# Output-projection tail: source and gating of the last squares for the post-norm, and placement of one Vector weight split

A Trainium2 kernel in raw Bass, reviewed for correctness before it was run.

## The reference

~~~python
import math
import jax
import jax.numpy as jnp
from jax import lax
import numpy as np
D_MODEL = 2048
BATCH = 1
SEQ = 512
DEPTH = 2
CHUNK = 64
N_MEM = 256
N_EVEN = (DEPTH + 1) // 2
N_ODD = DEPTH // 2
EPS = 1e-6
A_HEADS = 8
A_HEAD_DIM = 128
A_WIDTH = A_HEADS * A_HEAD_DIM
A_CONV = 4
B_HEADS = 8
B_QK_DIM = 64
B_QK_WIDTH = B_HEADS * 2 * B_QK_DIM
B_V_DIM = 2 * B_QK_DIM
B_WIDTH = B_HEADS * B_V_DIM
Q_BLOCK = 128
ROPE_THETA = 10000.0
C_WIDTH = D_MODEL
C_CONV = 3
M_HEADS = 4
M_HEAD_DIM = 128
M_WIDTH = M_HEADS * M_HEAD_DIM
AB_SIZES = (3 * A_WIDTH, A_WIDTH, A_HEADS, A_HEADS, B_QK_WIDTH, B_QK_WIDTH, B_WIDTH, B_WIDTH)
AB_IN = 4 * A_WIDTH + 2 * A_HEADS + 2 * B_QK_WIDTH + 2 * B_WIDTH
AB_OUT = A_WIDTH + B_WIDTH
kernel_name = 'hybrid_gdn_diffattn_shortconv_trunk'
def rms_norm(x, gain):
    xf = x.astype(jnp.float32)
    y = xf * lax.rsqrt(jnp.mean(xf * xf, axis=-1, keepdims=True) + EPS)
    return (y * gain.astype(jnp.float32)).astype(x.dtype)
def l2_normalize(x):
    xf = x.astype(jnp.float32)
    return (xf * lax.rsqrt(jnp.sum(xf * xf, axis=-1, keepdims=True) + EPS)).astype(x.dtype)
def split_sizes(t, sizes):
    return jnp.split(t, np.cumsum(sizes)[:-1].tolist(), axis=-1)
def causal_depthwise_conv(u, w):
    k = w.shape[0]
    return lax.conv_general_dilated(u, w[:, None, :].astype(u.dtype), window_strides=(1,),
                                    padding=[(k - 1, 0)], dimension_numbers=('NWC', 'WIO', 'NWC'),
                                    feature_group_count=u.shape[-1])
def rope_tables(seq, dim):
    inv_freq = ROPE_THETA ** (-jnp.arange(0, dim, 2, dtype=jnp.float32) / dim)
    ang = jnp.arange(seq, dtype=jnp.float32)[:, None] * inv_freq[None, :]
    return jnp.cos(ang), jnp.sin(ang)
def apply_rope(t, cos, sin):
    tf = t.astype(jnp.float32)
    t1, t2 = jnp.split(tf, 2, axis=-1)
    c = cos[None, :, None, None, :]
    s = sin[None, :, None, None, :]
    return jnp.concatenate([t1 * c - t2 * s, t2 * c + t1 * s], axis=-1).astype(t.dtype)
def lambda_init(layer):
    return 0.8 - 0.6 * math.exp(-0.3 * layer)
def gated_delta_rule(q, k, v, g, beta):
    bsz, seq, heads, dk = q.shape
    dv = v.shape[-1]
    n = seq // CHUNK
    f32 = jnp.float32
    def chunks(t):
        t = t.astype(f32).reshape((bsz, n, CHUNK, heads) + t.shape[3:])
        return jnp.moveaxis(t, 3, 1)
    q = chunks(q) * (dk ** -0.5)
    k = chunks(k)
    v = chunks(v)
    g = chunks(g)
    beta = chunks(beta)
    decay = jnp.cumsum(g, axis=-1)
    tril = jnp.tril(jnp.ones((CHUNK, CHUNK), dtype=bool))
    strict = jnp.tril(jnp.ones((CHUNK, CHUNK), dtype=bool), -1)
    diff = decay[..., :, None] - decay[..., None, :]
    gamma = jnp.where(tril, jnp.exp(jnp.where(tril, diff, 0.0)), 0.0)
    k_beta = k * beta[..., None]
    n_mat = jnp.where(strict, jnp.einsum('bhnid,bhnjd->bhnij', k_beta, k) * gamma, 0.0)
    eye = jnp.eye(CHUNK, dtype=f32)
    rhs = jnp.concatenate([v * beta[..., None], k_beta * jnp.exp(decay)[..., None]], axis=-1)
    sol = lax.linalg.triangular_solve(eye + n_mat, rhs, left_side=True, lower=True, unit_diagonal=True)
    u, w = sol[..., :dv], sol[..., dv:]
    qk = jnp.where(tril, jnp.einsum('bhnid,bhnjd->bhnij', q, k) * gamma, 0.0)
    q_dec = q * jnp.exp(decay)[..., None]
    k_dec = k * jnp.exp(decay[..., -1:] - decay)[..., None]
    chunk_decay = jnp.exp(decay[..., -1])
    def step(state, xs):
        qk_i, qd_i, kd_i, u_i, w_i, cd_i = xs
        v_new = u_i - jnp.einsum('bhcd,bhde->bhce', w_i, state)
        o = jnp.einsum('bhcd,bhde->bhce', qd_i, state) + jnp.einsum('bhij,bhje->bhie', qk_i, v_new)
        state = state * cd_i[..., None, None] + jnp.einsum('bhcd,bhce->bhde', kd_i, v_new)
        return state, o
    xs = tuple(jnp.moveaxis(t, 2, 0) for t in (qk, q_dec, k_dec, u, w, chunk_decay))
    state0 = jnp.zeros((bsz, heads, dk, dv), f32)
    _, o = lax.scan(step, state0, xs)
    return jnp.transpose(o, (1, 0, 3, 2, 4)).reshape(bsz, seq, heads, dv)
def differential_attention(q, k, v, lam):
    bsz, seq = q.shape[:2]
    nqb = seq // Q_BLOCK
    scale = B_QK_DIM ** -0.5
    qb = jnp.transpose(q.reshape(bsz, nqb, Q_BLOCK, B_HEADS, 2, B_QK_DIM), (1, 0, 3, 4, 2, 5))
    kt = jnp.transpose(k, (0, 2, 3, 1, 4))
    vt = jnp.transpose(v, (0, 2, 1, 3)).astype(jnp.float32)
    key_chunk = jnp.arange(seq) // CHUNK
    def one_block(args):
        blk, q_blk = args
        s = jnp.einsum('bhmqd,bhmkd->bhmqk', q_blk, kt, preferred_element_type=jnp.float32) * scale
        q_chunk = (blk * Q_BLOCK + jnp.arange(Q_BLOCK)) // CHUNK
        allowed = key_chunk[None, :] <= q_chunk[:, None]
        p = jax.nn.softmax(jnp.where(allowed, s, -jnp.inf), axis=-1)
        a = p[:, :, 0] - lam * p[:, :, 1]
        return jnp.einsum('bhqk,bhkd->bhqd', a, vt)
    o = lax.map(one_block, (jnp.arange(nqb), qb))
    return jnp.transpose(o, (1, 0, 3, 2, 4)).reshape(bsz, seq, B_HEADS, B_V_DIM)
def ab_mixer(h, w_in, conv_w, a_log, dt_bias, a_norm, lam_params, b_norm, w_out, lam_init, cos, sin):
    bsz, seq, _ = h.shape
    qkv_a, z_a, b_a, g_a, q_b, k_b, v_b, z_b = split_sizes(h @ w_in, AB_SIZES)
    qkv_a = jax.nn.silu(causal_depthwise_conv(qkv_a, conv_w))
    q_a, k_a, v_a = jnp.split(qkv_a, 3, axis=-1)
    a_heads = lambda t: t.reshape(bsz, seq, A_HEADS, A_HEAD_DIM)
    q_a = l2_normalize(a_heads(q_a))
    k_a = l2_normalize(a_heads(k_a))
    beta = jax.nn.sigmoid(b_a.astype(jnp.float32))
    log_decay = -jnp.exp(a_log.astype(jnp.float32)) * jax.nn.softplus(g_a.astype(jnp.float32) + dt_bias.astype(jnp.float32))
    o_a = gated_delta_rule(q_a, k_a, a_heads(v_a), log_decay, beta).astype(h.dtype)
    y_a = rms_norm(o_a, a_norm) * jax.nn.silu(a_heads(z_a))
    q_b = apply_rope(q_b.reshape(bsz, seq, B_HEADS, 2, B_QK_DIM), cos, sin)
    k_b = apply_rope(k_b.reshape(bsz, seq, B_HEADS, 2, B_QK_DIM), cos, sin)
    lp = lam_params.astype(jnp.float32)
    lam = jnp.exp(jnp.sum(lp[0] * lp[1])) - jnp.exp(jnp.sum(lp[2] * lp[3])) + lam_init
    o_b = differential_attention(q_b, k_b, v_b.reshape(bsz, seq, B_HEADS, B_V_DIM), lam).astype(h.dtype)
    y_b = rms_norm(o_b, b_norm) * (1.0 - lam_init) * jax.nn.silu(z_b.reshape(bsz, seq, B_HEADS, B_V_DIM))
    y = jnp.concatenate([y_a.reshape(bsz, seq, A_WIDTH), y_b.reshape(bsz, seq, B_WIDTH)], axis=-1)
    return y @ w_out
def conv_mixer(h, w_in, conv_w, w_out):
    u, b_gate, c_gate, z = jnp.split(h @ w_in, 4, axis=-1)
    y = b_gate * causal_depthwise_conv(c_gate * u, conv_w)
    return (y * jax.nn.silu(z)) @ w_out
def memory_cross_attention(h, mem_h, w_q, w_kv, w_o):
    bsz, seq, _ = h.shape
    n_mem = mem_h.shape[1]
    q, z = jnp.split(h @ w_q, 2, axis=-1)
    k, v = jnp.split(mem_h @ w_kv, 2, axis=-1)
    q = q.reshape(bsz, seq, M_HEADS, M_HEAD_DIM)
    k = k.reshape(bsz, n_mem, M_HEADS, M_HEAD_DIM)
    v = v.reshape(bsz, n_mem, M_HEADS, M_HEAD_DIM)
    s = jnp.einsum('bshd,bmhd->bhsm', q, k, preferred_element_type=jnp.float32) * (M_HEAD_DIM ** -0.5)
    p = jax.nn.softmax(s, axis=-1)
    o = jnp.einsum('bhsm,bmhd->bshd', p.astype(v.dtype), v).reshape(bsz, seq, M_WIDTH)
    return (o * jax.nn.silu(z)) @ w_o
def setup_inputs(seed: int = 0) -> dict:
    key = jax.random.key(seed)
    ks = jax.random.split(key, 22)
    f32 = jnp.float32
    def normal(k, shape, scale):
        return jax.random.normal(k, shape, f32) * scale
    def gain(k, shape):
        return 1.0 + normal(k, shape, 0.05)
    dt = jnp.exp(jax.random.uniform(ks[10], (N_EVEN, A_HEADS), f32, math.log(1e-3), math.log(1e-1)))
    return {
        'x': normal(ks[0], (BATCH, SEQ, D_MODEL), 1.0),
        'mem': normal(ks[1], (BATCH, N_MEM, D_MODEL), 1.0),
        'norm_pre': gain(ks[2], (DEPTH, D_MODEL)),
        'norm_post': gain(ks[3], (DEPTH, D_MODEL)),
        'xattn_norm_pre': gain(ks[4], (DEPTH, D_MODEL)),
        'xattn_norm_post': gain(ks[5], (DEPTH, D_MODEL)),
        'mem_norm': gain(ks[6], (DEPTH, D_MODEL)),
        'ab_w_in': normal(ks[7], (N_EVEN, D_MODEL, AB_IN), D_MODEL ** -0.5),
        'a_conv': normal(ks[8], (N_EVEN, A_CONV, 3 * A_WIDTH), A_CONV ** -0.5),
        'a_A_log': jnp.log(jax.random.uniform(ks[9], (N_EVEN, A_HEADS), f32, 1.0, 16.0)),
        'a_dt_bias': jnp.log(jnp.expm1(dt)),
        'a_out_norm': gain(ks[11], (N_EVEN, A_HEAD_DIM)),
        'b_lambda': normal(ks[12], (N_EVEN, 4, B_QK_DIM), 0.1),
        'b_out_norm': gain(ks[13], (N_EVEN, B_V_DIM)),
        'ab_w_out': normal(ks[14], (N_EVEN, AB_OUT, D_MODEL), AB_OUT ** -0.5),
        'c_w_in': normal(ks[15], (N_ODD, D_MODEL, 4 * C_WIDTH), D_MODEL ** -0.5),
        'c_conv': normal(ks[16], (N_ODD, C_CONV, C_WIDTH), C_CONV ** -0.5),
        'c_w_out': normal(ks[17], (N_ODD, C_WIDTH, D_MODEL), C_WIDTH ** -0.5),
        'm_w_q': normal(ks[18], (DEPTH, D_MODEL, 2 * M_WIDTH), D_MODEL ** -0.5),
        'm_w_kv': normal(ks[19], (DEPTH, D_MODEL, 2 * M_WIDTH), D_MODEL ** -0.5),
        'm_w_o': normal(ks[20], (DEPTH, M_WIDTH, D_MODEL), M_WIDTH ** -0.5),
    }
def reference(x, mem, norm_pre, norm_post, xattn_norm_pre, xattn_norm_post, mem_norm,
              ab_w_in, a_conv, a_A_log, a_dt_bias, a_out_norm, b_lambda, b_out_norm, ab_w_out,
              c_w_in, c_conv, c_w_out, m_w_q, m_w_kv, m_w_o):
    cos, sin = rope_tables(x.shape[1], B_QK_DIM)
    for layer in range(DEPTH):
        h = rms_norm(x, norm_pre[layer])
        if layer % 2 == 0:
            e = layer // 2
            y = ab_mixer(h, ab_w_in[e], a_conv[e], a_A_log[e], a_dt_bias[e], a_out_norm[e],
                         b_lambda[e], b_out_norm[e], ab_w_out[e], lambda_init(layer), cos, sin)
        else:
            o = layer // 2
            y = conv_mixer(h, c_w_in[o], c_conv[o], c_w_out[o])
        x = x + rms_norm(y, norm_post[layer])
        h = rms_norm(x, xattn_norm_pre[layer])
        m = rms_norm(mem, mem_norm[layer])
        y = memory_cross_attention(h, m, m_w_q[layer], m_w_kv[layer], m_w_o[layer])
        x = x + rms_norm(y, xattn_norm_post[layer])
    return x
_drawn_inputs = setup_inputs
def setup_inputs(seed=0):
    import zlib
    import numpy as np
    out = dict(_drawn_inputs(seed))
    spreads = {}
    factors = {}
    for name, (base, spread) in spreads.items():
        noise = np.random.default_rng([zlib.crc32(name.encode()), seed]).standard_normal(out[name].shape)
        drawn = base * np.exp(spread * noise) if base else spread * noise
        out[name] = jnp.asarray(drawn.astype(out[name].dtype))
    for name, factor in factors.items():
        out[name] = (out[name] * factor).astype(out[name].dtype)
    return out
~~~

## The kernel before

This version passed the check below.

Parts that the change does not touch are left out, as marked.

~~~python
import concourse.bass as bass
import concourse.mybir as mybir
import math
from contextlib import ExitStack
import numpy as np
F32, F32R = mybir.dt.float32, mybir.dt.float32r
ALU, ACT, AX = mybir.AluOpType, mybir.ActivationFunctionType, mybir.AxisListType
P = 128
T, D, MEM = 512, 2048, 256
KT = D // P
TT = T // P
EPS = 1e-6
HEADS, HD = 8, 128
QK = 64
MH = 4
CH = 64
LAM_INIT = 0.8 - 0.6 * math.exp(0.0)
AB_B = 4 * 1024 + 2 * HEADS
RAW_SLOTS, SPLIT_SLOTS = 4, 4
CW = 4 * 256
NEG = -1e30
BASE = 16
LEVELS = (16,)
AB_ITERS = 8
C_AB, P_AB = 0, 0
C_KV, P_KV = C_AB + 16 * AB_ITERS, P_AB + 4 * AB_ITERS
C_OUT0, P_OUT0 = C_KV + 32, P_KV + 6
C_Q0, P_Q0 = C_OUT0 + 32, P_OUT0 + 8
C_O0, P_O0 = C_Q0 + 16, P_Q0 + 4
C_C, P_C = C_O0 + 8, P_O0 + 8
C_OUT1, P_OUT1 = C_C + 128, P_C + 32
C_Q1, P_Q1 = C_OUT1 + 32, P_OUT1 + 8
C_O1, P_O1 = C_Q1 + 16, P_Q1 + 4
CHUNKS = C_O1 + 8
CONST = {}
# ... lines 36 to 40 left out
CONST_W = _at
RESIDENT_W = CONST["cos"][0]
PARAM = {}
# ... lines 44 to 49 left out
PARAM_W = _at
# ... lines 51 to 65 left out
D_HOPS = (["tr", "dk", "qb", "e1", "e2", "vb", "e5"] + [f"{x}{s}" for s in (4, 5) for x in ("p", "y")]
          + ["uw"] + [f"{x}{c}" for c in range(T // CH) for x in ("r", "s")] + ["ft"])
B_HOPS = ["vt"]
# ... lines 69 to 71 left out
C_HOPS = ["s0"] + [x for h in range(MH - 1) for x in (f"t{h}", f"s{h + 1}", f"o{h}")] + [f"t{MH - 1}", f"o{MH - 1}"]
# ... lines 73 to 83 left out
D_PLACES = {"tr": 2, "dk": 7, "qb": 4, "e1": 0, "e2": 4, "vb": 5, "e5": 5, "p": 1, "y4": 3, "y5": 2, "uw": 1, "r0": 2,
            "r": 1, "s0": 2, "s2": 2, "s4": 2, "s6": 2, "s": 1, "s7": 4}
B_REPLY = {"vt": 1.2, "a": 0.8, "a00": 2.0, "a10": 2.0, "b": 1.2, "b03": 1.8, "b13": 1.8, "f": 0.6}
D_SLOTS, B_SLOTS = placed(D_HOPS, 1, D_PLACES), weighted(B_HOPS, 18, 63, B_REPLY)
C_PLACES = {"s0": 5, "t": 0, "s": 2, "o": 2, "t3": 2}
C_SLOTS = placed(C_HOPS, 42, C_PLACES)
LAST_UNITS = ([(f, t) for f in (0, 1) for t in range(TT)] + [(f, t) for f in (2, 3) for t in (0, 1)]
              + [(f, t) for t in (2, 3) for f in (2, 3)])
MEM_TURNS = (2, 7, 8, 9, 10, 11, 12, 13)
TURN_Q, TURN_K = 3, 7
SPLIT_BEHIND = (9, 13)
AHEAD = 2
ACT_AHEAD, VECTOR_AHEAD = (1, 6, 7, 11, 12), (5, 8, 9, 13, 14)
def split_ahead(split, tiles_, k, c0):
    if k in tiles_:
        split(c0 + tiles_.index(k) + 3)
def ab_done(pair):
    return C_AB + 4 * (pair - P_AB + 1)
def z_head(it, like, n):
    return HEADS + 2 * (it - 4) + n if like >= 4 else 2 * it + n
START_SPLITS = {(0, 0): 0, (0, 1): 1, (1, 1): 2, (1, 3): 3, (2, 1): 4, (2, 3): 5, (3, 1): 6, (3, 3): 7}
# ... lines 105 to 114 left out
def build(nc, books, dram):
    ctx = ExitStack()
    with ctx:
        sb = lambda name, width, dt=F32: ctx.enter_context(nc.sbuf_tensor(name, [P, width], dt))
        sem = lambda name: ctx.enter_context(nc.semaphore(name))
        steps = lambda name: Steps(sem(name), books.setdefault(name, {}))
        X = sb("residual", KT * T)
# ... lines 122 to 132 left out
        acc = [ctx.enter_context(nc.psum_tensor(f"acc{n}", [P, T], F32)) for n in range(4)]
        m01 = ctx.enter_context(nc.psum_tensor("m01", [P, 2, T], F32))
        m23 = ctx.enter_context(nc.psum_tensor("m23", [P, 2, T], F32))
        M = [m01[:, 0, :], m01[:, 1, :], m23[:, 0, :], m23[:, 1, :]]
# ... lines 137 to 213 left out
        raw_in = [sem(f"raw_in{n}") for n in range(RAW_SLOTS)]
        hi_ready, lo_ready, chunk_used = sem("hi_ready"), sem("lo_ready"), sem("chunk_used")
        acc_free = sem("acc_free")
        blocks_out, blocks_in, inverse_out, inverse_in = (sem(n) for n in ("blocks_out", "blocks_in", "inverse_out", "inverse_in"))
        const_set = sem("const_set")
        decay_out, decay_in = sem("decay_out"), sem("decay_in")
        SM, SA, SV, SG = steps("start_mm"), steps("start_act"), steps("start_vec"), steps("start_pool")
        EA, EV = steps("evac_act"), steps("evac_vec")
        GM, GA, GV, GG = steps("delta_mm"), steps("delta_act"), steps("delta_vec"), steps("delta_pool")
        BM, BA, BV, BG = steps("attn_mm"), steps("attn_act"), steps("attn_vec"), steps("attn_pool")
        MM, MA, MV, MG = steps("mem_mm"), steps("mem_act"), steps("mem_vec"), steps("mem_pool")
        OA, OG = steps("outproj_act"), steps("outproj_pool")
        ZA, ZV = steps("split_act"), steps("split_vec")
        NM, NA, NV, NG = steps("norm_mm"), steps("norm_act"), steps("norm_vec"), steps("norm_pool")
        CM, CA, CV = steps("cross_mm"), steps("cross_act"), steps("cross_vec")
        VA, VV = steps("conv_act"), steps("conv_vec")
        TA, TV = steps("z_act"), steps("z_vec")
        FM, FA, FV, FG = steps("final_mm"), steps("final_act"), steps("final_vec"), steps("final_pool")
        block = ctx.enter_context(nc.Block())
        LAYERS_Q, LAYERS_O, P_Q, P_O = (C_Q0, C_Q1), (C_O0, C_O1), (P_Q0, P_Q1), (P_O0, P_O1)
        @block.sync
        def _(sp):
# ... lines 236 to 264 left out
            def decay_rows(i):
                sp.wait_ge(decay_out, 16)
                sp.wait_ge(chunk_used, C_AB + 12 + 16 * i)
                sp.dma_start(gam, dram["decays"].rearrange("(i r) n -> i (r n)", r=2 * TT)[bass.ds(i, 1), :].broadcast_to([P, 2 * T]))\
                    .then_inc(decay_in, 16)
# ... lines 270 to 321 left out
            for c in range(16):
                j, kt0 = opening_chunk(c)
                load(dram["c_w_in"], 32 * conv_sections[j] + kt0 // 4, C_C + c)
            with sp.Fori(1, 8) as n:
                for j, sec in enumerate(conv_sections):
                    load_pair(dram["c_w_in"], 32 * sec + 4 * n, C_C + 4 * j, n)
            for n in range(8):
                load_pair(dram["c_w_out"], 4 * n, C_OUT1 + 4 * n)
# ... lines 330 to 340 left out
        def _(act):
            is_split = set()
            def split(g, n=0):
# ... lines 344 to 350 left out
                if g >= SPLIT_SLOTS:
                    act.wait_ge(chunk_used, 16 * n + g - SPLIT_SLOTS + 1)
                act.activation(w_hi[:, s * CW:(s + 1) * CW], raw[:, c * CW:(c + 1) * CW], ACT.Copy)\
                    .then_inc(hi_ready, 1)
# ... lines 355 to 500 left out
            def mem_high(l, g):
                if g == 0 or (l, g) == (0, 4):
                    act.wait_ge(chunk_used, C_KV if l else C_KV - 2 if g else C_KV - 3)
                for k in (2 * g, 2 * g + 1):
                    act.activation(mem_h(H_hi, l, k), mem_k(k), ACT.Copy, scale=pcol("mem_norm", l * KT + k))\
# ... lines 506 to 533 left out
                        split(C_AB + 16 * like + c + AHEAD, it - like)
                    if like == 0:
                        projected(c)
                        convolved(c)
                        continue
                    if c == (0 if like <= 4 else 2):
                        reply("begin", i)
                    if c == 3 and like > 4:
                        reply("begin_k", i)
                    for k in range(4):
                        if k == 0:
                            projected(c)
                        for name in hops_at(names, slots, 4 * c + k, 4 * c + k + 1):
                            reply(name, i)
                        if behind and k == 0:
                            split(C_AB + 16 * like + c + AHEAD, it - like)
                        if k == 1:
                            convolved(c)
                        if like == 6 and c in (8, 10, 12, 14) and k == 0:
                            if c == 8:
                                act.wait_ge(*TV("z1", it))
                            mem_squares((c - 8) // 2)
                        if like == 7 and c >= 13 and k % 2:
                            mem_high(0, 2 * (c - 13) + k // 2)
                    if c == 15 and like <= 4:
                        reply("end", i)
                    if c == 15 and like == 4:
                        act.wait_ge(*GA.last())
                        act.dma_start(rope_tab, dram["constants"][:, RESIDENT_W:]).then_inc(tables_in, 16)
            ab_round(0, 0)
            with act.Fori(1, 4) as it:
                ab_round(it, 1)
            for it in range(4, AB_ITERS):
                ab_round(it, it)
            def split_input(r, src, c0, first=0, end=KT):
                if first == 0:
                    ZA.round(r)
                if end == KT:
                    split(c0 + 1)
                for k in range(first, end):
                    if k % 2 == 0:
                        if r == 1:
                            act.wait_ge(*VV("y1", k // 2))
                        elif k == KT - 2:
                            act.wait_ge(*BV("y1", 3))
                    act.wait_ge(chunk_used, c0 - 16 if r == 0 and k < 8 else c0 if r == 0 else c0 - 3 + k // 4)
                    act.activation(H_hi[:, k * T:(k + 1) * T], src(k), ACT.Copy).then_inc(*ZA.did(f"hi{k}"))
            def take_values(l):
                pair = P_KV + 3 * l + 2
                act.wait_ge(chunk_used, done_at(pair))
                act.wait_ge(acc_free, 2 * pair)
                act.wait_ge(*MG("pow"))
                act.wait_ge(*MV(f"lo1{4 * l + 11}"))
                for m in range(2):
                    act.activation(mv[:, (l * 2 + m) * MH * HD:(l * 2 + m + 1) * MH * HD], bank(pair, m), ACT.Copy,
                                   scale=t2[:, m:m + 1]).then_inc(acc_free, 1)
            for c in range(32):
                split(C_KV + c + AHEAD)
                if c % 16 >= 8 and c % 2 == 0:
                    split(C_KV + c + AHEAD + 1)
                if c == 16:
                    take_values(0)
                if c < 2:
                    mem_high(0, c + 6)
                if c in MEM_TURNS:
                    mem_high(1, MEM_TURNS.index(c))
                if c in (TURN_Q, TURN_K):
                    attn("begin_k" if c == TURN_K else "begin", 3)
                for name in hops_at(B_HOPS, B_SLOTS, 2 * c, 2 * c + 2):
                    attn(name, 3)
                if c >= 24:
                    split_input(0, xt, C_OUT0, c - 24, c - 23)
            take_values(1)
            def out_square(r, n, pair):
                for j in range(2):
                    final = (n, j) == (7, 1)
                    act.wait_ge(*((chunk_used, done_at(pair)) if final else (acc_free, 2 * pair + j + 1)))
                    if n:
                        act.wait_ge(*OG(f"a{2 * n + j - 2}", r))
                    act.activation(sqt[:, j * T:(j + 1) * T], bank(pair, j) if final else yt(2 * n + j), ACT.Square)\
                        .then_inc(*OA.did(f"s{2 * n + j}"))
            def out_phase(r, c0, p0, per):
                OA.round(r)
                for n in range(8):
                    for c in range(per):
                        split(c0 + per * n + c + 1)
                        if c == 0 and n:
                            out_square(r, n - 1, p0 + n - 1)
                for c in (1, 2):
                    split(c0 + 8 * per + c)
                out_square(r, 7, p0 + 7)
            def norm(r):
                NA.round(r)
                gain = ("x_pre", "norm_pre", "x_pre")[r]
                layer = (0, 1, 1)[r]
                for k in range(KT):
                    act.wait_ge(*(NG(f"x{k}", r) if k > 1 else NV(f"x{k}", r)))
                    if k > 1:
                        act.activation(H_hi[:, k * T:(k + 1) * T], xt(k), ACT.Copy, scale=pcol(gain, layer * KT + k))\
                            .then_inc(*NA.did(f"hi{k}"))
                    act.activation(yt(k), xt(k), ACT.Square).then_inc(*NA.did(f"sq{k}"))
                    split_ahead(split, ACT_AHEAD, k, (C_Q0, C_C, C_Q1)[r])
            def cross(l):
                CA.round(l)
                def gate(n):
                    for h in (2 * n, 2 * n + 1):
                        act.wait_ge(acc_free, 2 * (P_Q[l] + 2 + n) + h % 2 + 1)
                        act.activation(zt(h), cz[:, h * T:(h + 1) * T], ACT.Tanh, scale=0.5).then_inc(*CA.did(f"zt{h}"))
                def outputs(n):
                    act.wait_ge(chunk_used, LAYERS_Q[l] + 13)
                    for h in (2 * n, 2 * n + 1):
                        act.wait_ge(*CV(f"y{h}", l))
                        act.activation(H_hi[:, h * T:(h + 1) * T], cq[:, h * T:(h + 1) * T], ACT.Copy)\
                            .then_inc(*CA.did(f"hi{h}"))
                for c in range(16):
                    split(LAYERS_Q[l] + c + AHEAD)
                    for name in hops_at(C_HOPS, C_SLOTS, 4 * c, 4 * c + 4):
                        h = int(name[1])
                        if name[0] == "s":
                            act.wait_ge(*CV(f"nm{h}", l))
                            for t in range(TT):
                                act.activation(cp[:, t * MEM:(t + 1) * MEM], flat(m01)[:, t * MEM:(t + 1) * MEM],
                                               ACT.Exp, bias=nmx[:, t:t + 1], scale=q_scale[:, t:t + 1],
                                               accum_out=ssum[:, t:t + 1]).then_inc(*CA.did(f"p{h}"))
                        elif name[0] == "t":
                            act.wait_ge(*CM(name, l))
                            act.activation(cpt, flat(m23), ACT.Copy).then_inc(*CA.did(f"t{h}"))
                        else:
                            act.wait_ge(*CM(name, l))
                            act.activation(cq[:, h * T:(h + 1) * T], M[2], ACT.Copy, scale=0.5)\
                                .then_inc(*CA.did(f"o{h}"))
                    if c == 13:
                        gate(0)
                    if c == 15:
                        outputs(0)
                gate(1)
                outputs(1)
            split_input(0, xt, C_OUT0, 8)
            out_phase(0, C_OUT0, P_OUT0, 4)
            norm(0)
            cross(0)
            out_phase(1, C_O0, P_O0, 1)
            norm(1)
            def conv_tanh(n):
                for j in range(2):
                    act.wait_ge(acc_free, 2 * (P_C + 3) + j + 1 + 8 * n)
                    act.activation(uu[:, j * T:(j + 1) * T], bb[:, j * T:(j + 1) * T], ACT.Tanh, scale=0.5)\
                        .then_inc(*VA.did(f"z{j}"))
            def conv_group(n, first=False, last=False):
                for c in range(16):
                    split(C_C + c + 1, n)
                    if c == 0 and not first:
                        conv_tanh(n - 1)
# ... lines 687 to 718 left out
        def _(pe):
# ... lines 720 to 723 left out
            def chunk(g, pair, kt0, last_kt, width=T, hi=None, lo=None, ready=None, between=None, n=0):
# ... lines 725 to 732 left out
                for k in range(4):
# ... lines 734 to 742 left out
                    if k == 3:
                        last.then_inc(chunk_used, 1)
                    if between is not None:
                        between(k)
# ... lines 747 to 945 left out
            def value_chunks(g, pair, kt0, l, between):
# ... lines 947 to 951 left out
                for k in range(4):
                    kt = kt0 + k
                    for m in range(2):
# ... lines 955 to 959 left out
                        if (k, m) == (3, 1):
                            last.then_inc(chunk_used, 2)
                        between(2 * k + m)
            def mem_rms(c, k):
# ... lines 964 to 972 left out
            for c in range(32):
# ... lines 974 to 985 left out
                chunk(C_KV + c, P_KV + 3 * l + c % 16 // 4, 4 * (c % 4), KT - 1, width=MEM, between=between,
                      ready=(lambda kt: MV(f"lo{l}{kt}")) if c % 16 < 4 else None,
                      hi=lambda k: mem_h(H_hi, l, k), lo=lambda k: mem_h(H_lo, l, k))
            def ss_part(part, first, final):
                for t in range(TT):
                    last = pe.matmul(M[0][:, t:t + 1], part[:, t * P:(t + 1) * P], ones, start=first and t == 0,
                                     stop=final, skip_group_check=True)
                return last
            def last_chunk(g, pair, kt0, last_kt, r):
# ... lines 995 to 998 left out
                for j in range(2):
# ... lines 1000 to 1006 left out
                    if j == 0:
                        last.then_inc(*NM.did("last0"))
                    else:
                        last.then_inc(chunk_used, 1)
                    if j == int(last_kt < KT - 1):
                        pe.wait_ge(*OG("a13", r))
                        ss_part(acc_sq, True, False)
            def two_chunks(g, pair, ready):
                for half in range(2):
                    for n in range(2):
# ... lines 1017 to 1028 left out
                        if half == 1:
                            last.then_inc(chunk_used, 1)
            def out_phase(r, c0, p0, per, ready):
                NM.round(r)
                if per == 1:
                    two_chunks(c0, p0, ready)
                for n in range(0 if per > 1 else 2, 8):
                    for c in range(per):
                        if n == 7 and c == per - 1:
                            last_chunk(c0 + per * n + c, p0 + n, 4 * c, 4 * per - 1, r)
                        else:
                            chunk(c0 + per * n + c, p0 + n, 4 * c, 4 * per - 1, ready=ready if n == 0 else None)
            def norm(r):
                pe.wait_ge(*OA("s14", r))
                ss_part(sqt[:, 0:T], False, False)
                pe.wait_ge(*OA("s15", r))
                ss_part(sqt[:, T:2 * T], False, True).then_inc(*NM.did("ss"))
                pe.wait_ge(*NG("pow", r))
                rows(lambda t: M[1][:, t * P:(t + 1) * P], lambda t: powed[:, t:t + 1], TT).then_inc(*NM.did("rows"))
            def opening(r, c0, p0):
                high = lambda kt: NA(f"hi{kt}", r) if kt > 1 else NV(f"hi{kt}", r)
                pe.wait_ge(acc_free, 2 * p0)
                for q in range(4):
                    pe.wait_ge(lo_ready, c0 + 2 * q + 2)
                    for k in range(4):
                        kt = 4 * q + k
                        x = slice(kt * T, (kt + 1) * T)
                        at_ = lambda n, j: ((c0 + 2 * q + n) % SPLIT_SLOTS) * CW + k * 256 + j * P
                        pe.wait_ge(*high(kt))
                        if kt == KT - 1:
                            pe.wait_ge(*NV(f"lo{kt}", r))
                            for n, j in ((0, 0), (0, 1), (1, 0), (1, 1)):
# ... lines 1061 to 1064 left out
                                if j == 1:
                                    last.then_inc(chunk_used, 1)
                            continue
                        for n, j in ((0, 0), (0, 1), (1, 0), (1, 1)):
# ... lines 1069 to 1072 left out
                        for n, j in ((0, 0), (0, 1), (1, 0), (1, 1)):
# ... lines 1074 to 1076 left out
                            if k == 3 and j == 1:
                                last.then_inc(chunk_used, 1)
            def next_rms(r, c, k):
                if (c, k) == (9, 3):
                    pe.wait_ge(*NV("sum", r))
                    for t in range(TT):
                        last = pe.matmul(M[0][:, t:t + 1], acc_sq[:, t * P:(t + 1) * P], ones, start=True, stop=True)
                    last.then_inc(*NM.did("ss2"))
                if (c, k) == (10, 1):
                    pe.wait_ge(*NG("pow2", r))
                    rows(lambda t: M[1][:, t * P:(t + 1) * P], lambda t: powed[:, t:t + 1], TT)\
                        .then_inc(*NM.did("rows2"))
            def cross(l, r):
                CM.round(l)
# ... lines 1091 to 1123 left out
            def last_projection():
# ... lines 1125 to 1145 left out
                def turned(k):
# ... lines 1147 to 1150 left out
                    for t in range(TT):
                        last = pe.transpose(M[k % 4][:, t * P:(t + 1) * P], xt(k)[:, t * P:(t + 1) * P], ident)
                        if t == 0 and k in (6, 14):
                            last.then_inc(chunk_used, 2)
                    last.then_inc(*FM.did(f"x{k}"))
                for u in range(3):
# ... lines 1157 to 1165 left out
            def conv_group(n, first=False):
                if first:
                    opening(1, C_C, P_C)
                for c in range(8 if first else 0, 16):
                    chunk(C_C + c, P_C + c // 4, 4 * (c % 4), KT - 1, n=n,
                          between=(lambda k: next_rms(1, c, k)) if first else None)
            conv_group(0, first=True)
# ... lines 1173 to 1179 left out
        def _(dve):
            TTO, STT, TS = dve.tensor_tensor, dve.scalar_tensor_tensor, dve.tensor_scalar
# ... lines 1182 to 1418 left out
            def convolve(it, sec, n, k):
# ... lines 1420 to 1422 left out
                if k == 0:
                    dve.wait_ge(chunk_used, ab_done(pair))
                    if n:
                        dve.wait_ge(*EV.last())
# ... lines 1427 to 1438 left out
            def keep(it, sec, n):
                pair = P_AB + 4 * it + 1 + sec
                dve.wait_ge(chunk_used, ab_done(pair))
                TTO((qc, kc, vc)[sec][:, n * T:(n + 1) * T], bank(1 + sec, n), rs[:, :], ALU.mult).then_inc(acc_free, 1)
            def take_z(it, like):
                if like == 0:
                    dve.wait_ge(*SA("sq15"))
                dve.wait_ge(chunk_used, 7 if like == 0 else ab_done(P_AB + 4 * it))
                for n in range(2):
                    TTO(xt(z_head(it, like, n)), bank(0, n), rs[:, :], ALU.mult).then_inc(acc_free, 1)
# ... lines 1449 to 1520 left out
                        for k in range(4):
                            evacuated(c, k)
                        continue
                    if c == (0 if like <= 4 else 2):
                        reply("begin", i)
                    if c == 3 and like > 4:
                        reply("begin_k", i)
                    for k in range(4):
                        if k == 0:
                            projected(c)
                        for name in hops_at(names, slots, 4 * c + k, 4 * c + k + 1):
                            reply(name, i)
                        if behind and k == 0:
                            split(C_AB + 16 * like + c + AHEAD, it - like)
                        evacuated(c, k)
                        if like == 6 and c in (9, 11, 13, 15) and k == 1:
                            mem_add((c - 9) // 2)
                        if like == 7 and c >= 13 and k % 2:
                            mem_low(0, 2 * (c - 13) + k // 2)
            ab_round(0, 0)
            with dve.Fori(1, 4) as it:
                ab_round(it, 1)
            for it in range(4, AB_ITERS):
                ab_round(it, it)
            def take_keys(q):
                l, j = q // 4, q % 4
                pair = P_KV + 3 * l + j
                dve.wait_ge(*MV(f"lo1{4 * l + 2 * j + 1}"))
                dve.wait_ge(chunk_used, done_at(pair))
                dve.wait_ge(acc_free, 2 * pair)
                for n in range(2):
                    TTO(mkt(l, 2 * j + n), bank(pair, n, MEM), rs[:, 0:MEM], ALU.mult).then_inc(acc_free, 1)
            def split_input(r, src, c0, first=0, end=KT):
                if first == 0:
                    ZV.round(r)
                if end == KT:
                    split(c0 + 1)
                for k in range(first, end):
                    dve.wait_ge(*ZA(f"hi{k}", r))
                    TTO(H_lo[:, k * T:(k + 1) * T], src(k), H_hi[:, k * T:(k + 1) * T].bitcast(F32), ALU.subtract)\
                        .then_inc(*ZV.did(f"lo{k}"))
            for c in range(32):
                if c in (2, 3):
                    mem_rms(c)
                split(C_KV + c + AHEAD)
                if c % 16 >= 8 and c % 2 == 0:
                    split(C_KV + c + AHEAD + 1)
                if c == 0:
                    for n in range(2):
                        keep(7, 2, n)
                if c < 2:
                    mem_low(0, c + 6)
                if c in MEM_TURNS:
                    mem_low(1, MEM_TURNS.index(c))
                if c in (TURN_Q, TURN_K):
                    attn("begin_k" if c == TURN_K else "begin", 3)
                if c in (4, 8, 20, 24):
                    take_keys(c // 4 - 1)
                for name in hops_at(B_HOPS, B_SLOTS, 2 * c, 2 * c + 2):
                    attn(name, 3)
                if c >= 24:
                    split_input(0, xt, C_OUT0, c - 24, c - 23)
            def out_phase(r, c0, p0, per):
                def take(n):
                    if n < 7:
                        dve.wait_ge(chunk_used, done_at(p0 + n))
                    for j in range(2):
                        if n == 7:
                            dve.wait_ge(*(OA("s15", r) if j else NM("last0", r)))
                        dve.tensor_copy(yt(2 * n + j), bank(p0 + n, j)).then_inc(acc_free, 1)
                for n in range(8):
                    for c in range(per):
                        split(c0 + per * n + c + 1)
                        if c == 0 and n:
                            take(n - 1)
                for c in (1, 2):
                    split(c0 + 8 * per + c)
                take(7)
            def norm(r):
                NV.round(r)
                dve.wait_ge(*NM("ss", r))
                TS(stat[:, 0:4], M[0][:, 0:4], 1.0 / D, EPS, ALU.mult, ALU.add).then_inc(*NV.did("stat"))
                dve.wait_ge(*NM("rows", r))
                post = ("norm_post", "x_post", "norm_post", "x_post")[r]
                pre = ("x_pre", "norm_pre", "x_pre", None)[r]
                layer, next_layer = r // 2, (0, 1, 1, 1)[r]
                def scaled(k):
                    STT(out=yt(k), in0=yt(k), scalar=pcol(post, layer * KT + k), in1=M[1], op0=ALU.mult, op1=ALU.mult)\
                        .then_inc(*NV.did(f"y{k}"))
                def whole(k):
                    dve.wait_ge(*NV(f"y{k}", r))
                    TTO(xt(k), xt(k), yt(k), ALU.add).then_inc(*NV.did(f"x{k}"))
                    dve.wait_ge(*NV.last())
                    TS(H_hi[:, k * T:(k + 1) * T], xt(k), pcol(pre, next_layer * KT + k), None, ALU.mult)\
                        .then_inc(*NV.did(f"hi{k}"))
                    low(k)
                def low(k):
                    dve.wait_ge(*(NA(f"hi{k}", r) if k > 1 else NV.last()))
                    STT(out=H_lo[:, k * T:(k + 1) * T], in0=xt(k), scalar=pcol(pre, next_layer * KT + k),
                        in1=H_hi[:, k * T:(k + 1) * T].bitcast(F32), op0=ALU.mult, op1=ALU.subtract)\
                        .then_inc(*NV.did(f"lo{k}"))
                dve.wait_ge(acc_free, 2 * (P_OUT0 + 8, P_O0 + 8, P_OUT1 + 8, P_O1 + 8)[r])
                scaled(0)
                whole(0)
                scaled(1)
                scaled(2)
                whole(1)
                for k in range(3, KT + 2):
                    if k < KT:
                        scaled(k)
                    if k == 3 or k > 4:
                        low(k - 1 if k == 3 else k - 2)
                    split_ahead(split, VECTOR_AHEAD, k, (C_Q0, C_C, C_Q1)[r])
                dve.wait_ge(*NA("sq15", r))
            def sum_squares(r, c):
                for w in {7: (8,), 8: (4, 2, 1)}.get(c, ()):
                    if w < 8:
                        dve.wait_ge(*NV.last())
                    TTO(Y[:, 0:w * T] if w > 1 else acc_sq, Y[:, 0:w * T], Y[:, w * T:2 * w * T], ALU.add)\
                        .then_inc(*NV.did("sum"))
                if c == 9:
                    dve.wait_ge(*NM("ss2", r))
                    TS(stat[:, 0:4], M[0][:, 0:4], 1.0 / D, EPS, ALU.mult, ALU.add).then_inc(*NV.did("stat2"))
            def next_rows(r):
                dve.wait_ge(*NM("rows2", r))
                dve.tensor_copy(rs[:, :], M[1]).then_inc(*NV.did("rs"))
                dve.wait_ge(*NV.last())
            def cross(l, r):
                CV.round(l)
                def then(ins, tag=None):
                    ins.then_inc(*CV.did(tag))
                    dve.wait_ge(*CV.last())
                def take(n):
                    dve.wait_ge(chunk_used, LAYERS_Q[l] + opening_done(n))
                    for j in range(2):
                        dst = (cq, cz)[n // 2][:, (2 * (n % 2) + j) * T:(2 * (n % 2) + j + 1) * T]
                        if n < 2:
                            dve.tensor_copy(dst, bank(P_Q[l] + n, j)).then_inc(acc_free, 1)
                        else:
                            TTO(dst, bank(P_Q[l] + n, j), rs[:, :], ALU.mult).then_inc(acc_free, 1)
                def gate(n):
                    for h in (2 * n, 2 * n + 1):
                        o = slice(h * T, (h + 1) * T)
                        dve.wait_ge(*CA(f"zt{h}", l))
                        STT(out=cz[:, o], in0=zt(h), scalar=1.0, in1=cz[:, o], op0=ALU.add, op1=ALU.mult)\
                            .then_inc(*CV.did(f"zz{h}"))
                def outputs(n):
                    for h in (2 * n, 2 * n + 1):
                        o = slice(h * T, (h + 1) * T)
                        if n == 1 and h == 2:
                            dve.wait_ge(*CA("o3", l))
                        dve.wait_ge(*CV(f"zz{h}", l))
                        TTO(cq[:, o], cq[:, o], cz[:, o], ALU.mult).then_inc(*CV.did(f"y{h}"))
                    for h in (2 * n, 2 * n + 1):
                        o = slice(h * T, (h + 1) * T)
                        dve.wait_ge(*CA(f"hi{h}", l))
                        TTO(H_lo[:, o], cq[:, o], H_hi[:, o].bitcast(F32), ALU.subtract).then_inc(*CV.did(f"lo{h}"))
                def reply(name):
# ... lines 1679 to 1751 left out
            def take_conv(n, j, first=False):
                dve.wait_ge(chunk_used, C_C + (opening_done(j) if first else 4 * (j + 1)) + 16 * n)
                if j == 1:
                    dve.wait_ge(acc_free, 2 * (P_C + 1) + 8 * n)
# ... lines 1756 to 1795 left out
            def conv_group(n, first=False, last=False):
                for c in range(16):
                    split(C_C + c + 1, n)
                    if first and c in (5, 8):
                        if c == 5:
                            split(C_C + 8)
                            split(C_C + 9)
                        take_conv(n, c // 8, first)
                    if first:
# ... lines 1805 to 1830 left out
        def _(pool):
# ... lines 1832 to 1874 left out
            for r in range(3):
# ... lines 1876 to 1881 left out
                else:
                    pool.wait_ge(*NM("ss2", r - 1))
                pool.memset(acc_sq, 0.0).then_inc(*OG.did())
                for k in range(KT - 2):
# ... lines 1886 to 1903 left out
            pool.tensor_tensor(y4, y4, token_x(3, 3), ALU.add).then_inc(*FG.did("z33"))
def done_at(pair):
    for p0, c0, n, per in ((P_O1, C_O1, 8, 1), (P_Q1, C_Q1, 4, 4), (P_OUT1, C_OUT1, 8, 4), (P_C, C_C, 32, 4),
                           (P_O0, C_O0, 8, 1), (P_OUT0, C_OUT0, 12, 4), (P_KV + 5, C_KV + 24, 1, 8), (P_KV + 3, C_KV + 16, 2, 4),
                           (P_KV + 2, C_KV + 8, 1, 8), (P_AB, C_AB, 34, 4)):
        if not isinstance(pair, int) or pair >= p0:
            return c0 + per * (pair - p0 + 1)
def shape_constants():
    c = np.zeros((P, CONST_W), np.float32)
# ... lines 1913 to 1928 left out
    put("cos", np.tile(np.cos(angle), (4, 1)))
    put("sin", np.concatenate([-np.sin(angle), np.sin(angle)] * 2, axis=0))
    return c
def kernel(x, mem, norm_pre, norm_post, xattn_norm_pre, xattn_norm_post, mem_norm, ab_w_in, a_conv, a_A_log,
# ... lines 1933 to 1952 left out
    for final in (False, True):
        nc = bacc.Bacc("TRN2", target_bir_lowering=False, num_devices=1, dynamic_dma_scratch_size=128)
        dram = {n: nc.dram_tensor("in_" + n, a.shape, F32, kind="ExternalInput").ap() for n, a in arrays.items()}
        dram["out"] = nc.dram_tensor("out", (T, D), F32, kind="ExternalOutput").ap()
        dram["blocks"] = nc.dram_tensor("diagonal_blocks", (64, BASE * BASE), F32, kind="Internal").ap()
        dram["decays"] = nc.dram_tensor("decay_rows", (4 * HEADS, P), F32, kind="Internal").ap()
        dram["inverses"] = nc.dram_tensor("block_inverses", (BASE, 64 * BASE), F32, kind="Internal").ap()
# ... lines 1960 to 1963 left out
~~~

## The change

The change shortens the path from the last output-projection matmuls to the post-norm's sum of squares. ScalarE now squares the last two column pairs straight from their PSUM accumulators as soon as TensorE reports them, without waiting for VectorE's copies into `yt`. These are the pairs whose banks are not rewritten until after the norm's sums. VectorE also defers one of its two look-ahead weight splits to the time it would spend waiting for the `rows` broadcast, so that `take(7)` and the statistic start earlier.

~~~diff
--- before.py
+++ after.py
@@ -605,10 +605,11 @@
                     split_input(0, xt, C_OUT0, c - 24, c - 23)
             take_values(1)
             def out_square(r, n, pair):
                 for j in range(2):
-                    final = (n, j) == (7, 1)
-                    act.wait_ge(*((chunk_used, done_at(pair)) if final else (acc_free, 2 * pair + j + 1)))
+                    final = n >= 6
+                    act.wait_ge(*(NM("last0", r) if (n, j) == (7, 0) else (chunk_used, done_at(pair)) if final else
+                                  (acc_free, 2 * pair + j + 1)))
                     if n:
                         act.wait_ge(*OG(f"a{2 * n + j - 2}", r))
                     act.activation(sqt[:, j * T:(j + 1) * T], bank(pair, j) if final else yt(2 * n + j), ACT.Square)\
                         .then_inc(*OA.did(f"s{2 * n + j}"))
@@ -1592,15 +1593,15 @@
                     for c in range(per):
                         split(c0 + per * n + c + 1)
                         if c == 0 and n:
                             take(n - 1)
-                for c in (1, 2):
-                    split(c0 + 8 * per + c)
+                split(c0 + 8 * per + 1)
                 take(7)
             def norm(r):
                 NV.round(r)
                 dve.wait_ge(*NM("ss", r))
                 TS(stat[:, 0:4], M[0][:, 0:4], 1.0 / D, EPS, ALU.mult, ALU.add).then_inc(*NV.did("stat"))
+                split((C_Q0, C_C, C_Q1)[r] + 2)
                 dve.wait_ge(*NM("rows", r))
                 post = ("norm_post", "x_post", "norm_post", "x_post")[r]
                 pre = ("x_pre", "norm_pre", "x_pre", None)[r]
                 layer, next_layer = r // 2, (0, 1, 1, 1)[r]
~~~

## The check

The check is the build for the chip, then a run in the instruction-level simulator with its race detector on. The run must end, and the outputs must be finite and agree with the reference within bounds. The ways it can end:

A. it passes
B. a data race: two accesses to the same memory (SBUF, PSUM or DRAM) that nothing orders, a PSUM bank conflict among them
C. a semaphore race: a wait that different increments can meet, or an increment or clear that is not ordered with a wait and can change what the wait sees
D. deadlock or hang: instructions wait on each other for ever, whether the build finds the cycle, the simulator stops, or the run times out
E. NaN or inf turns up in an output or on the way
F. wrong values: finite, but they differ from the reference by more than the check allows
G. a read of memory that was never written or still holds another tile's data, or an access out of bounds
H. the build refuses the kernel: no space, an operand or instruction that the hardware rules do not allow, or a check of the builder such as low-precision accumulation
I. the chip stops the program with an error

## The review, before the run

**Least trusted: the PSUM banks of pairs `p0+6` and `p0+7`, now read by two engines.**

Before, only (7,1) was squared from PSUM. VectorE's copy of that bank came afterwards, through `dve.wait_ge(*(OA("s15", r) if j else NM("last0", r)))`. Every other square read `yt` after `acc_free` reached `2 * pair + j + 1`, which is the increment on the copy itself. So no accumulator in this phase was open to both engines at once.

Now `final = n >= 6` gives these cases:

- **(6,0) and (6,1):** ScalarE waits `chunk_used >= done_at(p0+6)`, which is `c0 + 7*per`, and then `a10` or `a11`. VectorE's `take(6)` waits for the same `chunk_used` value and runs `tensor_copy(yt(12..13), bank(p0+6, j))`. The `a` waits concern Pool and `sqt`. Nothing orders copy and square.
- **(7,0):** ScalarE waits `NM("last0", r)` and `a12`; VectorE's copy waits the same `NM("last0", r)`. With `per == 4`, `a12` is probably long past, so one PE increment releases both onto the same bank.
- **(7,1):** still ordered, because the copy waits for `s15`.

Each accumulator is `[P, T]` fp32, 512 × 4 = 2048 bytes, one full bank over all four quadrants. Both instructions read all of it. That leaves three unordered bank pairs per round, over three rounds.

Both are reads, so the values are not torn by program semantics. But the Trainium skill's PSUM page counts ScalarE read against VectorE read on one bank and quadrant as a collision. The retained `s15` wait is consistent with a need to keep these readers apart. A detector that treats bank access this way stops first at `take(6)` against `s12` in round 0. A detector that looks only for a write among the pair would let it through. That is the main doubt.

**PSUM reuse.** Pair `p0+8` shares banks with `p0+6`. Before `opening`, PE's `norm` waits `OA("s15", r)`, which follows s12 to s14 in ScalarE order. `opening` also waits `acc_free, 2 * p0` for the copies. Safe.

**Completeness of the sums.** `chunk_used` is attached to the last matmul of a chunk, and `last0` to the last matmul of half 0. `done_at` gives `c0+28` for `per=4` and `c0+7` for `per=1` at n=6. Correct.

**`sqt` reuse.** `a{2*n+j-2}` still guards each half. Pool produces `a0` to `a13`, and the waits need at most `a13`. Safe.

**Deadlock.** `last0` is issued before PE's `a13` wait in both `last_chunk` forms. s12 and s13 need only pair 6 and earlier adds; s14 needs `last0` and `a12`. s15 needs the last chunk, whose only new neighbour is `a13`. No cycle.

**Deferred split.** `c0 + 8*per` equals `C_Q0`, `C_C` and `C_Q1` for r = 0, 1, 2. `split((C_Q0, C_C, C_Q1)[r] + 2)` is therefore the same chunk, still before `VECTOR_AHEAD` starts at +3. PE needs only chunks +0 and +1 for its first opening step, and the norm's `ss` and `rows` do not need chunk +2. The count and order of `lo_ready` are unchanged. The ScalarE high split still waits `chunk_used >= next_c0 - 1`, so the slot is free.

**`yt` ownership.** Norm-time ScalarE writes to `yt(k)` still wait `NV` or `NG` `x{k}`, which follows the copy and the scaling. Losing the `acc_free` wait opens no SBUF overwrite.

**Semaphores.** `NM` is incremented by PE, and `OA` keeps the same steps per round. Removing waits on `acc_free` changes no increment.

**Numerics and shapes.** The bank and its fp32 copy hold the same values and have the same `[128, 512]` shape. No unwritten bytes are read.

Chances: A 34, B 57, C 2, D 2, E 0.5, F 1.5, G 1, H 1, I 1.

Forecast: B.

## The result

The version failed with a data race.

~~~text
PsumBankConflict: PSUM bank conflict (core 0): Activation READ(acc0) and the earlier DVE READ(acc0) both use PSUM bank 0, partitions 0-31, and nothing orders them: the earlier instruction is DVE instruction #1043 and engine Activation is only synchronized with DVE instructions through #1040. Two engines may not access one 2048-byte PSUM bank within the same 32-partition quadrant at the same time, reads included and whether or not their bytes overlap (here partitions 0-127 on DVE and 0-127 on Activation): the bank is one single-ported RAM per partition and the hardware does not arbitrate. On trn2 the NEFF runs to completion and NRT reports TRAINIUM_NC_ERROR_TYPE_PSUM_COLLISION (NRT_EXEC_COMPLETED_WITH_ERR, code 1004), a colliding read can return corrupted data and a colliding Activation or DVE write is mostly dropped; measured for every pairing of a PE write, an Activation read or write and a DVE read or write in one block, clean across quadrants and across banks. Order the two with a semaphore wait, or put them on different banks. (neuron-cc's scheduler fences such pairs, in a pass concourse does not run; Tile serializes the accesses to each PSUM bank.)
Prior Instruction I-13745 : DVE TensorCopy wait:S[chunk_used]>=188 out=[dt.float32@work_set+6144:[[17024, 128], [1, 512]]] in=[dt.float32@acc0_set:[[512, 128], [1, 512]]]  update:S[acc_free]++1
Current Instruction I-2405 : ACT Activation wait:S[outproj_pool]>=12 out=[dt.float32@work_set+8704:[[17024, 128], [1, 512]]] in=[dt.float32@acc0_set:[[512, 128], [1, 512]], 0, 1, 0] func=ActivationFunctionType.Square  update:S[outproj_act]++1
~~~

## The repair

A later version passed the same check. Against the failing version:

~~~diff
--- before.py
+++ after.py
@@ -1577,23 +1577,23 @@
                     attn("begin_k" if c == TURN_K else "begin", 3)
                 if c in (4, 8, 20, 24):
                     take_keys(c // 4 - 1)
                 for name in hops_at(B_HOPS, B_SLOTS, 2 * c, 2 * c + 2):
                     attn(name, 3)
                 if c >= 24:
                     split_input(0, xt, C_OUT0, c - 24, c - 23)
             def out_phase(r, c0, p0, per):
                 def take(n):
-                    if n < 7:
+                    if n < 6:
                         dve.wait_ge(chunk_used, done_at(p0 + n))
                     for j in range(2):
-                        if n == 7:
-                            dve.wait_ge(*(OA("s15", r) if j else NM("last0", r)))
+                        if n >= 6:
+                            dve.wait_ge(*OA(f"s{2 * n + j}", r))
                         dve.tensor_copy(yt(2 * n + j), bank(p0 + n, j)).then_inc(acc_free, 1)
                 for n in range(8):
                     for c in range(per):
                         split(c0 + per * n + c + 1)
                         if c == 0 and n:
                             take(n - 1)
                 split(c0 + 8 * per + 1)
                 take(7)
             def norm(r):
~~~

## Why

**The fault.** The changed `out_square` sets `final = n >= 6`, so ScalarE squares `bank(pair, j)` for pairs `p0+6` and `p0+7`. VectorE's `take(n)` still copies the same banks with `dve.tensor_copy(yt(2 * n + j), bank(p0 + n, j))`. For n = 6 both engines wait on TensorE for the same `chunk_used >= done_at(p0 + 6)`, and ScalarE also waits for Pool's `a10` or `a11`. Neither waits for the other.

**The numbers in the message.** With `AB_ITERS = 8`, `C_KV` is 128 and `P_KV` is 32, so `C_OUT0` is 160 and `P_OUT0` is 38. Then `done_at(44)` is 160 + 4 × 7 = 188, the wait printed on the DVE copy. Its output offset 6144 is 12 × 512, which fits `yt(12)`. The copy is therefore the first one of `take(6)` in round 0.

The Activation waits for `outproj_pool` >= 12. Pool's round opens with one counted `memset`, so `a0` would be step 2 and `a10` step 12. Square (6,0) waits for `a10`, so the Activation is `s12`. Part of the Pool code is left out, but the value fits.

**The gap of three.** In VectorE's order, `split(c0 + 27)` is followed by `split(c0 + 28)`, `split(c0 + 29)` and then the copy. If each split counts as one instruction, #1043 is the copy and #1040 is the split of chunk `c0 + 27`. That is the last chunk TensorE needs before `chunk_used` can reach 188. Through that semaphore ScalarE knows VectorE's progress up to that split and no further. This is a fit of the count, since the body of `split` is left out.

**What used to order them.** Before the change, `s12`, `s13` and `s14` waited for `acc_free` at `2 * pair + j + 1`, which is the copy's own increment, and then read `yt`. Only (7,1) was squared from PSUM, and its copy waited for `OA("s15", r)`. The change removed the `acc_free` edge for three squares and added no edge in the other direction. (6,1) stands as (6,0) does. For (7,0) both engines wait for `NM("last0", r)`. The tool stopped at the first pair, so those two are read from the code, not run.

**The repair.** `if n >= 6: dve.wait_ge(*OA(f"s{2 * n + j}", r))` makes each of the four copies wait for the square of its own bank. That increment sits on the Activation itself, so the copy starts after the read has finished. This is a cure by ordering, not a silenced check.

`if n < 6:` on the `chunk_used` wait only drops a wait that is now implied. `s12` has already waited for that value, and `s13` follows it on ScalarE.

No cycle arises. `s12` and `s13` need chunks up to `c0 + 7 * per - 1`, which is `c0 + 27` in round 0, and the sums `a10` and `a11`. `s14` needs `last0` and `a12`. None of them needs a later copy or split from VectorE.

The deferred split in `norm` and the new `last0` wait in `out_square` remain in the repaired version. The deferred split had no part in this conflict. The `last0` wait is sound once the copy waits for `s14`.

**Not settled.** Nothing shown tells whether the failing version would have given right values had the detector let it through, nor what the added ordering costs in time.

## On a chip

It can do harm on a chip: the Trainium skill's page "PSUM — Partial Sum Buffer" reports that ScalarE and VectorE reads overlapping on one bank and quadrant raise `PSUM_COLLISION`, end with status 1004 and mostly return wrong data, and the tool message names the same error and code and says that a colliding read can return corrupted data. Here that could spoil `yt` or the squares behind the post-norm. Whether the two reads would overlap in time in this kernel is not shown by any run.

## The review in hindsight

The forecast was right, and the review named the very pair the tool reported: "`take(6)` against `s12` in round 0". The step that decided it was setting the two waits side by side. Both engines wait for `chunk_used >= done_at(p0+6)`, the `a` waits concern only Pool and `sqt`, and so "Nothing orders copy and square". It also read the surviving `s15` wait as consistent with a need to keep the two readers apart.

The one flaw is the hedge that a detector looking "only for a write among the pair would let it through", which left 34 on A. The PSUM page it cited includes reads against reads in the collision rule. The previous version had also ordered the two readers of (7,1), the one accumulator it both squared and copied from PSUM, through the `s15` wait that the review noted. Both pointed to B more firmly than the chances given.

"Three rounds" rests partly on calls left out of the listing.

## What to carry to other kernels

When a consumer is switched from an SBUF copy to the PSUM bank itself and the copy stays, the wait on the copy may go away and the bank gains a second reader. List every access to the bank and look for a semaphore edge between each two that run on different engines; a shared wait on the producer orders neither against the other. Two reads count on PSUM: ScalarE and VectorE may not be in one bank and quadrant at the same time.
